# A change to a kernel

A Trainium2 kernel in raw Bass. Each change is traced through the code before it is run; then its result is given, and at the end why.

## The inputs

From the reference program:

~~~python
D_MODEL = 1024
BATCH = 1
SEQ = 256
DEPTH = 1
DEC_BATCH = 8
DEC_SEQ = 1
PAST_LEN = 2048
PAGE_SIZE = 128
N_META = 16
CONV_WIDTH = 31
D_CONV = D_MODEL
N_RET_HEADS = 4
RET_DK = D_MODEL // N_RET_HEADS
RET_DV = 2 * RET_DK
D_QK = N_RET_HEADS * RET_DK
D_V = N_RET_HEADS * RET_DV
CHUNK = 128
ROPE_BASE = 10000.0
N_GROUPS = 4
EXPERTS_PER_GROUP = 4
N_EXPERTS = N_GROUPS * EXPERTS_PER_GROUP
TOP_K_INNER = 2
D_EXPERT = D_MODEL // 2
EPS = 1e-6
D_IN = 2 * D_CONV + 2 * D_QK + 2 * D_V + 2 * D_MODEL
kernel_name = 'hybrid_conv_retention_hmoe_step'
_drawn_inputs = setup_inputs
def setup_inputs(seed: int = 0) -> dict:
    key = jax.random.key(seed)
    ks = jax.random.split(key, 32)
    def nrm(k, shape, scale):
        return jax.random.normal(k, shape, jnp.float32) * scale
    L = DEPTH
    return {
        'x_prompt': nrm(ks[0], (BATCH, SEQ, D_MODEL), 1.0),
        'x_sample': nrm(ks[1], (DEC_BATCH, DEC_SEQ, D_MODEL), 1.0),
        'state_ret': nrm(ks[2], (L, DEC_BATCH, N_RET_HEADS, RET_DK, RET_DV), 0.5),
        'state_conv': nrm(ks[3], (L, DEC_BATCH, CONV_WIDTH - 1, D_CONV), 0.5),
        'meta_tokens': nrm(ks[4], (N_META, D_MODEL), 1.0),
        'norm_mix_g': 1.0 + nrm(ks[5], (L, D_MODEL), 0.02),
        'w_in': nrm(ks[6], (L, D_MODEL, D_IN), D_MODEL ** -0.5),
        'b_gates': nrm(ks[7], (L, 2 * D_MODEL), 0.02),
        'conv_w': nrm(ks[8], (L, CONV_WIDTH, D_CONV), CONV_WIDTH ** -0.5),
        'conv_b': nrm(ks[9], (L, D_CONV), 0.02),
        'conv_ln_g': 1.0 + nrm(ks[10], (L, D_CONV), 0.02),
        'conv_ln_b': nrm(ks[11], (L, D_CONV), 0.02),
        'w_conv_out': nrm(ks[12], (L, D_CONV, D_MODEL), D_CONV ** -0.5),
        'ret_gn_g': 1.0 + nrm(ks[13], (L, D_V), 0.02),
        'w_ret_out': nrm(ks[14], (L, D_V, D_MODEL), D_V ** -0.5),
        'w_o': nrm(ks[15], (L, D_MODEL, D_MODEL), D_MODEL ** -0.5),
        'norm_ffn_g': 1.0 + nrm(ks[16], (L, D_MODEL), 0.02),
        'w_coarse': nrm(ks[17], (L, D_MODEL, N_GROUPS), D_MODEL ** -0.5),
        'b_coarse': nrm(ks[18], (L, N_GROUPS), 0.01),
        'w_fine': nrm(ks[19], (L, D_MODEL, N_EXPERTS), D_MODEL ** -0.5),
        'b_fine': nrm(ks[20], (L, N_EXPERTS), 0.01),
        'w_gate_e': nrm(ks[21], (L, N_EXPERTS, D_MODEL, D_EXPERT), D_MODEL ** -0.5),
        'w_up_e': nrm(ks[22], (L, N_EXPERTS, D_MODEL, D_EXPERT), D_MODEL ** -0.5),
        'w_down_e': nrm(ks[23], (L, N_EXPERTS, D_EXPERT, D_MODEL), D_EXPERT ** -0.5),
        'norm_final_g': 1.0 + nrm(ks[24], (D_MODEL,), 0.02),
    }
def setup_inputs(seed=0):
    import zlib
    import numpy as np
    out = dict(_drawn_inputs(seed))
    spreads = {}
    factors = {'b_gates': 8.0,
     'conv_ln_g': 19.187,
     'conv_ln_b': 18.75,
     'ret_gn_g': 21.54,
     'b_coarse': 22.365,
     'b_fine': 31.529,
     'norm_final_g': 7.822,
     'norm_ffn_g': 5.113}
    for name, (base, spread) in spreads.items():
        noise = np.random.default_rng([zlib.crc32(name.encode()), seed]).standard_normal(out[name].shape)
        drawn = base * np.exp(spread * noise) if base else spread * noise
        out[name] = __import__('jax').numpy.asarray(drawn.astype(out[name].dtype))
    for name, factor in factors.items():
        out[name] = (out[name] * factor).astype(out[name].dtype)
    return out
~~~

## The kernel

This version passes the check below. Parts that the changes do not touch are left out, as marked.

~~~python
import concourse.bass as bass
from concourse import mybir
from contextlib import ExitStack
import numpy as np
D = 1024
KT = D // 128
SEQ, NMETA, NSAMP = 256, 16, 8
TP = NMETA + SEQ
T = TP + NSAMP
TOKENS = [(0, 128), (128, 128), (256, T - 256)]
NH, DK, DV = 4, 256, 512
ET = NH * DV // 128
# ... lines 13 to 20 left out
N = T - NMETA
MT = [(0, 128), (128, 128), (256, N - 256)]
ROUNDS = -(-N // CAP)
BANKS = 7
WS = 3
RS = 5
# ... lines 27 to 32 stand in the diff
                  ("norm_ffn", 8), ("norm_final", 8)):
    PAR[_name] = _n
    _n += _k
# ... lines 36 to 38 left out
for _name, _k in (("ident", 128), ("eps", 1), ("cos", T), ("sin", T), ("mask", NH * TP), ("kdecay", 3 * NH),
# ... lines 40 to 79 left out
def constants():
# ... lines 81 to 84 left out
    half = DK // 2
# ... lines 86 to 94 left out
    for tt, (t0, n) in enumerate(TOKENS):
# ... lines 96 to 103 left out
UNITS = []
# ... lines 105 to 111 left out
NMIX = len(UNITS)
# ... lines 113 to 122 left out
FIRST = {}
# ... lines 124 to 162 left out
def _tiles():
    add = TILES.append
    for f in range(KT):
        add((("xt", f), "D"))
    for w in range(NMIX):
# ... lines 168 to 180 left out
        if GLU <= w < EXTRA_END:
# ... lines 182 to 196 left out
            if k >= 6 and (k - 6) % 4 == 0 and k <= 18:
                add((("gm", (k - 6) // 4), "D"))
            if k >= 7 and (k - 7) % 4 == 0 and k <= 19:
# ... lines 200 to 216 stand in the diff
        for hf in range(2):
            add((("xp", 0, hf, r), "D"))
        for e in range(NE + 1):
# ... lines 220 to 223 left out
            if e + 1 < NE:
                for hf in range(2):
                    add((("xp", e + 1, hf, r), "D"))
# ... lines 227 to 245 left out
def build(nc, A, W, L, H2, YD, C, C2, O):
    f32, f32r = mybir.dt.float32, mybir.dt.float32r
    ALU, ACT, AX = mybir.AluOpType, mybir.ActivationFunctionType, mybir.AxisListType
    ctx = ExitStack()
    with ctx:
        def sb(name, shape, dt=f32):
            return ctx.enter_context(nc.sbuf_tensor(name, shape, dt))
        def sem(name):
            return ctx.enter_context(nc.semaphore(name))
        con = sb("con", [128, NCON])
        vec = sb("vec", [128, NVEC])
        ssq = sb("ssq", [128, 3])
        std = sb("std", [128, 3])
        warm = sb("warm", [1, 8])
        xT = sb("xT", [128, KT, N])
        raw = [sb(f"raw{i}", [128, 2048]) for i in range(WS)]
        w_hi = sb("w_hi", [128, WS, 1024], f32r)
        w_lo = sb("w_lo", [128, WS, 1024], f32r)
        sg = sb("sg", [128, 2, T])
        rstd = sb("rstd", [128, T])
# ... lines 266 to 272 stand in the diff
        with ExitStack() as mx:
            def mo(sets):
                out, most = {}, 0
# ... lines 276 to 282 left out
                mx.enter_context(nc.sbuf_tensor(f"hold_{s[0][0]}", [128, most // 4], f32))
# ... lines 284 to 303 left out
        with ExitStack() as me:
            def mt(name, shape, dt=f32):
                return me.enter_context(nc.sbuf_tensor(name, shape, dt))
# ... lines 307 to 317 left out
            t_f, sgm, aT_hi, aT_lo, lg, lg0, rt, o12, member, prod, V_, posc, most, A_ = early
# ... lines 319 to 326 left out
            xk = mt("xk", [128, 3, D])
            mcon = mt("mcon", [128, NMCON])
            Y = mt("Y", [128, 2, D])
            xg = mt("xg", [128, 2, D])
        with ExitStack() as me:
            me.enter_context(nc.sbuf_tensor("over_early", [128, n_early // 4], f32))
            h2 = me.enter_context(nc.sbuf_tensor("h2", [128, 3, D], f32))
# ... lines 334 to 338 left out
        g_b = Y[:, 0, :]
# ... lines 340 to 352 left out
        ident = cst("ident")
# ... lines 354 to 362 left out
        x_in = [sem(f"x_in{i}") for i in range(3)]
        ident_in, con_in, vec_in, sc_in, xT_in = (sem(n) for n in ("ident_in", "con_in", "vec_in", "sc_in", "xT_in"))
        table_ready, std0_ready, xs_ready = sem("table_ready"), sem("std0_ready"), sem("xs_ready")
        raw_in = [sem(f"raw_in{i}") for i in range(RS)]
        S_in = [sem(f"S_in{i}") for i in range(2)]
        S_stored = [sem(f"S_stored{i}") for i in range(2)]
        Sp_stored = [sem(f"Sp_stored{i}") for i in range(2)]
        rows_stored, y_stored = sem("rows_stored"), sem("y_stored")
        hi_ready, lo_ready = sem("hi_ready"), sem("lo_ready")
        tile_ready = sem("tile_ready")
        act_freed, dve_freed = sem("act_freed"), sem("dve_freed")
        act_chain, dve_chain = sem("act_chain"), sem("dve_chain")
        S_used, S_scaled = sem("S_used"), sem("S_scaled")
        sig_ready, sq_ready, h_ready, hhi_ready, hlo_ready = (sem(n) for n in ("sig_ready", "sq_ready", "h_ready", "hhi_ready", "hlo_ready"))
        qk_ready, qm_ready, oc_ready, osq_ready, std_ready = (sem(n) for n in ("qk_ready", "qm_ready", "oc_ready", "osq_ready", "std_ready"))
        y_ready, yhi_ready, ylo_ready = sem("y_ready"), sem("yhi_ready"), sem("ylo_ready")
        m_ready, mhi_ready, mlo_ready = sem("m_ready"), sem("mhi_ready"), sem("mlo_ready")
        cc_ready, csq_ready, cz_ready, chi_ready, clo_ready, csig_ready = (sem(n) for n in ("cc_ready", "csq_ready", "cz_ready", "chi_ready", "clo_ready", "csig_ready"))
        conv_step, osb_ready, rot_ready, x2_ready = sem("conv_step"), sem("osb_ready"), sem("rot_ready"), sem("x2_ready")
        ex_ready, d_ready, member_ready, pos_ready = (sem(n) for n in ("ex_ready", "d_ready", "member_ready", "pos_ready"))
        ssq_ready, std2_ready, wrg_ready, h2_ready, A_ready = (sem(n) for n in (
            "ssq_ready", "std2_ready", "wrg_ready", "h2_ready", "A_ready"))
# ... lines 385 to 390 stand in the diff
        yy_in = [sem(f"yy_in{i}") for i in range(3)]
        gf_in = sem("gf_in")
        fin_t, fin_y, fin_ssq, fin_std, fin_h = (sem(n) for n in ("fin_t", "fin_y", "fin_ssq", "fin_std", "fin_h"))
        def bank(name):
            return banks[TILE[name][0] % BANKS]
        def seen(e, name):
            e.wait_ge(tile_ready, TILE[name][0] + 1)
        def evacuated(e, name):
            _, f, k = TILE[name]
            e.wait_ge(act_freed if f == "A" else dve_freed, k)
# ... lines 401 to 448 left out
        def _(sp):
            for tt, (t0, nt) in enumerate(TOKENS):
                sp.dma_start(x_tok[0:nt, tt, :], L["tokens"][t0:t0 + nt]).then_inc(x_in[tt], 16)
            def load_weights(c):
                before = RAW_BEFORE[c]
                if before is None and c >= NCM:
                    sp.wait_ge(clo_ready, KT)
                elif before is not None:
                    if before < NCM:
                        sp.wait_ge(lo_ready, 2 * before + 2)
                    else:
                        sp.wait_ge(chunk_lo, before - NCM + 1)
                src = W[c if c < NCM else NCM + (c - NCM) % NCE]
                sp.dma_start(raw[raw_slot(c)][:, :], src).then_inc(raw_in[raw_slot(c)], 16)
# ... lines 463 to 469 stand in the diff
            dve_is_done(sp)
            def more(r):
                for c in range(NCM + r * NCE, NCM + (r + 1) * NCE):
                    load_weights(c)
            later_rounds(sp, more)
        @block.gpsimd
        def _(pool):
# ... lines 477 to 493 left out
            pool.dma_start(xT[:, :, :], L["tokens_t"]).then_inc(xT_in, 16)
            for s in range(16):
                if s >= 1 and s <= NH:
                    h = s - 1
                    for dt in range(2):
                        evacuated(pool, ("S", h, dt))
# ... lines 500 to 505 left out
            evacuated(pool, ("ut", 1))
            ut = utok[0:PAD + NSAMP, :, :].rearrange("p a b -> p (a b)")
            pool.dma_start(O["conv_prompt"][0, 0], ut[0:PAD, :]).then_inc(rows_stored, 16)
            pool.dma_start(O["conv_sample"][0, :, CW - 2, :], ut[PAD:PAD + NSAMP, :]).then_inc(rows_stored, 16)
            pool.wait_ge(rows_stored, 16 * 3)
            pool.wait_ge(clo_ready, KT)
            pool.dma_start(mcon[:, :], C2).then_inc(mcon_in, 16)
# ... lines 513 to 518 stand in the diff
                pool.indirect_dma_start(xg[:, e % 2, :], None, H2, bass.IndirectOffsetOnAxis(ap=idx[:, e:e + 1], axis=0),
                                        bounds_check=N - 1, oob_is_err=False).then_inc(xg_in[e % 2], 16)
            def scatter(e, rd):
                evacuated(pool, ("dn", e, 1, rd))
                pool.indirect_dma_start(YD, bass.IndirectOffsetOnAxis(ap=idx[:, NE + e:NE + e + 1], axis=0), Y[:, e % 2, :], None,
                                        bounds_check=2 * N - 1, oob_is_err=False).then_inc(y_out[e % 2], 16)
            def experts_pool(rd):
# ... lines 526 to 528 left out
                for e in range(NE + 2):
                    if e + 2 < NE:
                        seen(pool, ("xp", e, 1, rd))
# ... lines 532 to 540 left out
        def _(act):
            n = {"chain": 0}
            def link(ins):
                n["chain"] += 1
                ins.then_inc(act_chain, 1)
                act.wait_ge(act_chain, n["chain"])
            def hi(w):
                if w >= NMIX:
# ... lines 549 to 553 left out
                act.activation(part_view(w_hi, w), raw_view(w), ACT.Copy).then_inc(hi_ready, 1)
            def hi_chunk(k):
                c = NCM + k
                act.wait_ge(raw_in[raw_slot(c)], 16 * RAW_COUNT[c])
# ... lines 558 to 571 stand in the diff
            act.dma_start(vec[:, :], L["vectors"]).then_inc(vec_in, 16)
            act.wait_ge(table_ready, 1)
            act.activation(warm[:, 0:1], std[0:1, 0:1], ACT.Sqrt)
            act.wait_ge(ident_in, 16)
            for tt, (t0, nt) in enumerate(TOKENS):
                act.wait_ge(x_in[tt], 16)
                link(act.activation(xs_tok[0:nt, tt, :], x_tok[0:nt, tt, :], ACT.Square, accum_out=ssq[0:nt, tt:tt + 1]))
                act.activation(std[0:nt, tt:tt + 1], ssq[0:nt, tt:tt + 1], ACT.Sqrt, scale=1.0 / D,
# ... lines 580 to 583 left out
            for f in range(KT):
                seen(act, ("xt", f))
                act.activation(h_hi[:, f, :], bank(("xt", f))[:, 0:T], ACT.Copy,
                               scale=par[:, PAR["norm_mix"] + f:PAR["norm_mix"] + f + 1]).then_inc(hhi_ready, 1)
            hi(1)
            for w in range(NMIX):
                s, i = UNITS[w]
                hi(w + 2)
                if w > GRET and w <= GRET + 16:
                    f = w - 1 - GRET
                    act.wait_ge(y_ready, f + 1)
                    act.activation(on_hi[:, f, :], oT[:, f, :], ACT.Copy).then_inc(yhi_ready, 1)
                if w > FIRST["cout"] and w <= FIRST["cout"] + 8:
                    f = w - 1 - FIRST["cout"]
                    act.wait_ge(m_ready, f + 1)
                    act.activation(m_hi[:, f, :], yb[:, f, :], ACT.Copy).then_inc(mhi_ready, 1)
                if s in ("q", "k"):
# ... lines 601 to 604 left out
                    free(act.activation(qk[:, p % 2, i % 2, :], bank(("m", w))[:, 0:T], ACT.Copy,
                                        scale=1.0 if s == "q" else DK ** -0.5))
# ... lines 607 to 616 left out
                if s == "gret":
# ... lines 618 to 621 left out
                    act.activation(sg[:, g % 2, :], bank(("m", w))[:, 0:T], ACT.Sigmoid).then_inc(sig_ready, 1)
# ... lines 623 to 639 left out
                if GLU <= w < EXTRA_END:
# ... lines 641 to 643 left out
                    if k < NH:
                        for tt in range(3):
# ... lines 646 to 651 left out
                            ins = act.activation(k_tok[0:nt, k % 2, tt, :], bank(nm)[0:nt, col:col + DK], ACT.Copy,
                                                 scale=kdecay[0:nt, tt, k:k + 1])
# ... lines 654 to 678 left out
                    if k >= 6 and (k - 6) % 4 == 0 and k <= 18:
# ... lines 680 to 683 left out
                        act.activation(gsq[:, :, :], oT[:, 4 * h:4 * h + 4, :], ACT.Square).then_inc(osq_ready, 1)
# ... lines 685 to 697 left out
                if GLU - 1 <= w < GRET - 1:
# ... lines 699 to 701 left out
                    act.activation(v, v, ACT.Copy, scale=GAMMA[s2 // 4]).then_inc(S_scaled, 1)
                if w == FIRST["cout"] - 4:
# ... lines 704 to 706 left out
                    act.activation(ln_sq[:, :, :], conv[:, :, :], ACT.Square).then_inc(csq_ready, 1)
# ... lines 708 to 710 left out
                if w == FIRST["cout"] - 2:
                    act.wait_ge(cz_ready, 1)
                    for f in range(KT):
                        g = par[:, PAR["ln_g"] + f:PAR["ln_g"] + f + 1]
                        b = par[:, PAR["ln_b"] + f:PAR["ln_b"] + f + 1]
                        act.activation(ln_sq[:, f, :], conv[:, f, :], ACT.Sigmoid, scale=g, bias=b).then_inc(csig_ready, 1)
                if w == FIRST["cout"] - 1:
                    for f in range(KT):
                        act.wait_ge(cz_ready, 2 + f)
                        act.activation(c_hi[:, f, :], conv[:, f, :], ACT.Copy).then_inc(chi_ready, 1)
                if w == FIRST["wo"] + 4:
                    hi_chunk(0)
                if w == FIRST["wo"] + 5:
# ... lines 724 to 735 stand in the diff
            act.activation(rt[:, :, 8:9], rt[:, :, 8:9], ACT.Exp).then_inc(d_ready, 1)
            act.activation(warm[:, 4:5], eps[0:1, :], ACT.Sigmoid)
            def x_parts(e, rd):
                for hf in range(2):
                    seen(act, ("xp", e, hf, rd))
                    act.activation(x_hi[:, e % 2, 4 * hf:4 * hf + 4, :],
                                   bank(("xp", e, hf, rd))[:, :].rearrange("p (k c) -> p k c", k=4), ACT.Copy).then_inc(xhi_ready, 1)
            def experts_act(rd):
# ... lines 744 to 752 left out
                for e in range(NE + 1):
                    g = n_e + e
                    if e < NE:
# ... lines 756 to 760 left out
                        act.activation(sgm[:, e % 2, :], bank(("hg", e, rd))[:, :], ACT.Sigmoid).then_inc(sg2_ready, 1)
                    if e > 0:
# ... lines 763 to 765 left out
                        act.activation(aT_hi[:, :, :], bank(("tr", e - 1, rd))[:, :].rearrange("p (k c) -> p k c", k=4),
                                       ACT.Copy).then_inc(aThi_ready, 1)
# ... lines 768 to 783 left out
        def _(dve):
            n = {"chain": 0, "conv": 0, "u": -1}
            def link(ins):
                n["chain"] += 1
                ins.then_inc(dve_chain, 1)
                dve.wait_ge(dve_chain, n["chain"])
            def free(ins):
                ins.then_inc(dve_freed, 1)
            def lo(w):
                if w >= NMIX:
                    return
                dve.wait_ge(hi_ready, w + 1)
                dve.tensor_tensor(part_view(w_lo, w), raw_view(w), part_view(w_hi, w).bitcast(f32), ALU.subtract).then_inc(lo_ready, 1)
            def lo_chunk(k):
# ... lines 798 to 807 stand in the diff
                    convs += [(2 * p, t), (2 * p + 1, t)]
            def conv_steps(k):
                for _ in range(k):
# ... lines 811 to 819 left out
                    if t == 0:
                        dve.tensor_scalar(out, src, w_t, par[:, PAR["conv_b"] + f:PAR["conv_b"] + f + 1],
                                          ALU.mult, ALU.add).then_inc(conv_step, 1)
# ... lines 823 to 829 left out
            for tt, (t0, nt) in enumerate(TOKENS):
                dve.wait_ge(std0_ready, tt + 1)
                link(dve.reciprocal(std[0:nt, tt:tt + 1], std[0:nt, tt:tt + 1]))
                dve.tensor_scalar(xs_tok[0:nt, tt, :], x_tok[0:nt, tt, :], std[0:nt, tt:tt + 1], None, ALU.mult).then_inc(xs_ready, 1)
# ... lines 834 to 841 left out
            dve.tensor_tensor(wrg[:, :, :], wr, par[:, PAR["norm_ffn"]:PAR["norm_ffn"] + KT].rearrange("p (k a) -> p k a", a=1)
                              .broadcast_to([128, KT, 20]), ALU.mult).then_inc(wrg_ready, 1)
# ... lines 844 to 846 left out
            for w in range(NMIX):
# ... lines 848 to 872 left out
                if s == "gret":
# ... lines 874 to 881 left out
                    dve.scalar_tensor_tensor(out=oT[:, i, :], in0=oT[:, i, :], scalar=g, in1=tg[:, i % 2, :],
                                             op0=ALU.mult, op1=ALU.mult).then_inc(y_ready, 1)
                if s == "gate_b":
                    evacuated(dve, ("m", FIRST["ret"] + 2 * i + 1))
                    dve.wait_ge(sig_ready, 16 + i + 1)
                    free(dve.tensor_tensor(yb[:, i, :], yb[:, i, :], sg[:, i % 2, :], ALU.mult))
                if s == "cout":
                    seen(dve, ("m", w))
                    evacuated(dve, ("m", FIRST["gate_a"] + i))
                    free(dve.tensor_tensor(ga[:, i, :], bank(("m", w))[:, 0:T], ga[:, i, :], ALU.mult))
                    evacuated(dve, ("m", w))
                    dve.tensor_tensor(yb[:, i, :], yb[:, i, :], ga[:, i, :], ALU.add).then_inc(m_ready, 1)
                if s == "wo":
# ... lines 895 to 913 stand in the diff
                if w in (6, 7):
                    if w == 6:
                        dve.wait_ge(sc_in, 16)
                    for f in range(4 * (w - 6), 4 * (w - 6) + 4):
                        wb = cw[:, f:f + 1, 0:CW - 1].broadcast_to([128, NSAMP, CW - 1])
                        v = stT[:, f, :].rearrange("p (b t) -> p b t", b=NSAMP)
                        last = dve.tensor_tensor(v, v, wb, ALU.mult)
                    link(last)
                    sl = slice(4 * (w - 6), 4 * (w - 6) + 4)
                    link(dve.tensor_reduce(out=csamp[:, sl, :], in_=stT[:, sl, :].rearrange("p f (b t) -> p f b t", b=NSAMP),
                                      axis=AX.X, op=ALU.add))
# ... lines 925 to 943 left out
                if GLU <= w < EXTRA_END:
# ... lines 945 to 973 left out
                    if k >= 7 and (k - 7) % 4 == 0 and k <= 19:
# ... lines 975 to 980 left out
                        dve.tensor_tensor(v, v, rb, ALU.mult).then_inc(std_ready, 1)
# ... lines 982 to 993 left out
                if w == FIRST["cout"] - 3:
                    evacuated(dve, ("lv",))
                    link(dve.reciprocal(rstd[:, :], rstd[:, :]))
                    rb = rstd[:, :].rearrange("p (a t) -> p a t", a=1).broadcast_to([128, KT, T])
                    dve.wait_ge(csq_ready, 1)
                    dve.tensor_tensor(conv[:, :, :], conv[:, :, :], rb, ALU.mult).then_inc(cz_ready, 1)
                    dve.wait_ge(cz_ready, 1)
                if w == FIRST["cout"] - 1:
                    for f in range(KT):
                        g = par[:, PAR["ln_g"] + f:PAR["ln_g"] + f + 1]
                        b = par[:, PAR["ln_b"] + f:PAR["ln_b"] + f + 1]
                        dve.wait_ge(csig_ready, f + 1)
                        link(dve.tensor_scalar(conv[:, f, :], conv[:, f, :], g, b, ALU.mult, ALU.add))
                        dve.tensor_tensor(conv[:, f, :], conv[:, f, :], ln_sq[:, f, :], ALU.mult).then_inc(cz_ready, 1)
# ... lines 1008 to 1022 stand in the diff
            rank4, rank16 = (mcon[:, MCON[f"rank{n}"]:MCON[f"rank{n}"] + n].rearrange("p (a k) -> p a k", a=1).broadcast_to([128, 3, n])
                             for n in (4, 16))
            L4, F16 = lg[:, :, 0:4], lg[:, :, 4:20]
# ... lines 1026 to 1028 left out
            def first_max(out, src, high, rank, n):
                link(dve.tensor_tensor(tmp[:, :, 0:n], src, high.broadcast_to([128, 3, n]), ALU.is_equal))
                link(dve.tensor_tensor(tmp[:, :, 0:n], tmp[:, :, 0:n], rank, ALU.mult))
                link(dve.tensor_reduce(out=top, in_=tmp[:, :, 0:n], axis=AX.X, op=ALU.max))
                link(dve.tensor_tensor(out, tmp[:, :, 0:n], top.broadcast_to([128, 3, n]), ALU.is_equal))
            link(dve.tensor_reduce(out=v1, in_=L4, axis=AX.X, op=ALU.max))
            dve.tensor_tensor(ex, L4, v1.broadcast_to([128, 3, 4]), ALU.subtract).then_inc(ex_ready, 1)
            first_max(og, L4, v1, rank4, 4)
            link(dve.tensor_scalar(og, og, -1.0, 3.0e38, ALU.add, ALU.mult))
            link(dve.tensor_tensor(sel.rearrange("p t (g i) -> p t g i", g=4), F16.rearrange("p t (g i) -> p t g i", g=4),
                                   og.rearrange("p t (g a) -> p t g a", a=1).broadcast_to([128, 3, 4, 4]), ALU.add))
            link(dve.tensor_reduce(out=v1, in_=sel, axis=AX.X, op=ALU.max))
            first_max(o1, sel, v1, rank16, 16)
            link(dve.scalar_tensor_tensor(out=sel, in0=o1, scalar=-3.0e38, in1=sel, op0=ALU.mult, op1=ALU.add))
            link(dve.tensor_reduce(out=v2, in_=sel, axis=AX.X, op=ALU.max))
            first_max(o2, sel, v2, rank16, 16)
# ... lines 1045 to 1053 stand in the diff
                    dve.tensor_tensor(V_[:, c, :, v, :], o12[:, c, :, :],
                                      rows[:, c, v, :].rearrange("p (t a) -> p t a", a=1).broadcast_to([128, 3, NE]), ALU.mult)
            seen(dve, ("pos",))
            b = bank(("pos",))
            psrc = b[:, 0:3 * NE].rearrange("p (t e) -> p t e", t=3)
            for c in range(2):
                dve.tensor_tensor(prod[:, c, 0:2, :], psrc[:, 0:2, :], o12[:, c, 0:2, :], ALU.mult)
                ins = dve.tensor_tensor(prod[0:8, c, 2, :], psrc[0:8, 2, :], o12[0:8, c, 2, :], ALU.mult)
            link(ins)
            free(dve.tensor_reduce(out=most[:, 0:1], in_=b[:, 3 * NE:4 * NE], axis=AX.X, op=ALU.max))
            link(dve.tensor_reduce(out=posc[:, :, :], in_=prod[:, :, :, :], axis=AX.X, op=ALU.add))
# ... lines 1065 to 1093 left out
                    free(dve.tensor_tensor(x_lo[:, e % 2, sl, :], bank(("xp", e, hf, rd))[:, :].rearrange("p (k c) -> p k c", k=4),
                                           x_hi[:, e % 2, sl, :].bitcast(f32), ALU.subtract))
# ... lines 1096 to 1134 left out
        def _(pe):
            at = {"i": 0}
            def opened(name):
                i = TILE[name][0]
                assert i == at["i"], (name, TILES[at["i"]])
                at["i"] += 1
                if i >= BANKS:
                    evacuated(pe, TILES[i - BANKS][0])
                return banks[i % BANKS]
            def done(ins):
                ins.then_inc(tile_ready, 1)
            def passes(out, w, ks, x_hi, x_lo, k0=0, m=None, first=True, last=True):
                hi, lo = part_view(w_hi, w), part_view(w_lo, w)
                cols = slice(0, 128) if m is None else slice(m * 128, (m + 1) * 128)
                for k in range(ks):
                    for j, (a, b) in enumerate(((hi, x_hi), (hi, x_lo), (lo, x_hi))):
# ... lines 1151 to 1154 left out
            for f in range(KT):
                b = opened(("xt", f))
                for tt, (t0, nt) in enumerate(TOKENS):
# ... lines 1158 to 1175 stand in the diff
                evacuated(pe, ("vb", s, 1))
                if s % 4 == 0 and h >= 1:
                    pe.wait_ge(osb_ready, h)
# ... lines 1179 to 1185 left out
            for w in range(NMIX):
# ... lines 1187 to 1201 left out
                else:
# ... lines 1203 to 1207 left out
                    if s == "wo":
                        xh, xl = m_hi, m_lo
                        if i == 0:
                            pe.wait_ge(mlo_ready, KT)
                    b = opened(("m", w))
                    if s == "wo":
# ... lines 1214 to 1222 stand in the diff
                    b = opened(("vt", j))
                    for tt, (t0, nt) in enumerate(TOKENS):
                        ins = pe.transpose(b[0:nt, tt * 128:tt * 128 + 128], vT[:, j % 2, t0:t0 + nt], ident)
                    done(ins)
                if GLU <= w < EXTRA_END:
                    k = w - GLU
                    if k < NH:
                        h = k
                        pe.wait_ge(rot_ready, 8)
                        b = opened(("score", h))
                        col = 0
                        for t0, nt in ((0, 128), (128, 128), (256, 16)):
# ... lines 1235 to 1303 left out
                    if k in (20, 21):
# ... lines 1305 to 1307 left out
                        for f in range(4):
                            ins = pe.transpose(b[0:PAD + NSAMP, f * 128:(f + 1) * 128], u[:, 4 * q + f, TP:UW], ident)
                        done(ins)
                if w == FIRST["cout"] - 4:
                    pe.wait_ge(conv_step, KT * CW + 1)
                    b = opened(("lm",))
# ... lines 1314 to 1316 left out
                if w == FIRST["cout"] - 3:
                    pe.wait_ge(csq_ready, 1)
                    b = opened(("lv",))
                    for f in range(KT):
# ... lines 1321 to 1327 stand in the diff
            before, ones = mcon[:, MCON["before"]:MCON["before"] + 128], mcon[:, MCON["ones"]:MCON["ones"] + 128]
            for tt, (_, nt) in enumerate(MT):
                for k in range(tt + 1):
                    nk = MT[k][1]
                    lhs = before if k == tt else ones
                    pe.matmul(b[0:nt, tt * NE:(tt + 1) * NE], lhs[0:nk, 0:nt], member[0:nk, k, :], start=k == 0, stop=k == tt)
            for k, (_, nk) in enumerate(MT):
                ins = pe.matmul(b[:, 3 * NE:4 * NE], ones[0:nk, :], member[0:nk, k, :], start=k == 0, stop=k == 2)
            done(ins)
            def find(rd):
                pe.wait_ge(A_ready, rd + 1)
                b = opened(("idx", rd))
# ... lines 1340 to 1344 left out
            def to_features(e, rd):
                pe.wait_ge(xg_in[e % 2], 16 * ((rd * NE + e) // 2 + 1))
                for hf in range(2):
                    b = opened(("xp", e, hf, rd))
                    for f in range(4):
                        at_f = (4 * hf + f) * 128
                        ins = pe.transpose(b[:, f * 128:(f + 1) * 128], xg[:, e % 2, at_f:at_f + 128], ident)
                    done(ins)
            def stream(out, chunk, rd, xh, xl, first, last):
# ... lines 1354 to 1356 left out
                for kk in range(4):
                    for j, (a, b) in enumerate(((xh, hi), (xl, hi), (xh, lo))):
                        ins = pe.matmul(out, a[:, kk, :], b[:, kk, :], start=first and kk == 0 and j == 0,
                                        stop=last and kk == 3 and j == 2)
                return ins
            def experts_pe(rd):
                find(rd)
# ... lines 1364 to 1372 stand in the diff
                                ins.then_inc(half_used, 1)
                        done(ins)
                    if e > 0:
                        evacuated(pe, ("hu", e - 1, rd))
                        b = opened(("tr", e - 1, rd))
                        for k in range(4):
                            ins = pe.transpose(b[:, k * 128:(k + 1) * 128], t_f[:, (e - 1) % 2, k * 128:(k + 1) * 128], ident)
# ... lines 1380 to 1382 left out
                    if e < NE:
                        b = opened(("hu", e, rd))
# ... lines 1385 to 1399 left out
        with nc.Block() as block_2:
            @block_2.scalar
            def _(act):
# ... lines 1403 to 1405 left out
                for tt, (t0, nt) in enumerate(MT):
                    act.wait_ge(fin_t, 2 * tt + 2)
                    act.activation(yy[0:nt, tt, 0, :], yt[0:nt, tt, :], ACT.Square, accum_out=ssq2[0:nt, tt, 0:1]).then_inc(fin_ssq, 1)
# ... lines 1409 to 1412 left out
            def _(dve):
                for tt, (t0, nt) in enumerate(MT):
                    dve.wait_ge(yy_in[tt], 16)
                    dve.scalar_tensor_tensor(out=yt[0:nt, tt, :], in0=yy[0:nt, tt, 0, :], scalar=wts[0:nt, 0, tt:tt + 1], in1=xk[0:nt, tt, :],
                                             op0=ALU.mult, op1=ALU.add).then_inc(fin_t, 1)
                    dve.wait_ge(fin_t, 2 * tt + 1)
                    dve.scalar_tensor_tensor(out=yt[0:nt, tt, :], in0=yy[0:nt, tt, 1, :], scalar=wts[0:nt, 1, tt:tt + 1], in1=yt[0:nt, tt, :],
                                             op0=ALU.mult, op1=ALU.add).then_inc(fin_t, 1)
                dve.wait_ge(gf_in, 16)
                for tt, (t0, nt) in enumerate(MT):
                    dve.wait_ge(fin_std, tt + 1)
                    dve.reciprocal(rs2[0:nt, tt:tt + 1], rs2[0:nt, tt:tt + 1]).then_inc(fin_h, 1)
                    dve.wait_ge(fin_h, 2 * tt + 1)
                    dve.scalar_tensor_tensor(out=yt[0:nt, tt, :], in0=yt[0:nt, tt, :], scalar=rs2[0:nt, tt:tt + 1], in1=gf_b[0:nt, :],
                                             op0=ALU.mult, op1=ALU.mult).then_inc(fin_h, 1)
            @block_2.sync
            def _(sp):
                sp.dma_start(yy[:, 0, :, :], YD[0:256, :].rearrange("(t c) d -> t c d", c=2)).then_inc(yy_in[0], 16)
                sp.dma_start(yy[0:8, 2, :, :], YD[512:2 * N, :].rearrange("(t c) d -> t c d", c=2)).then_inc(yy_in[2], 16)
                for tt in range(2):
                    sp.wait_ge(fin_h, 2 * tt + 2)
                    sp.dma_start(O["y_prompt"][0, tt * 128:(tt + 1) * 128], yt[:, tt, :]).then_inc(y_stored, 16)
                sp.wait_ge(fin_h, 6)
                sp.dma_start(O["y_sample"][:, 0, :], yt[0:8, 2, :]).then_inc(y_stored, 16)
                sp.wait_ge(y_stored, 16 * 3)
                for i in range(2):
                    sp.wait_ge(S_stored[i], 16 * 16)
                    sp.wait_ge(Sp_stored[i], 16 * NH)
# ... lines 1441 to 1480 left out
~~~

## The check

Each version is built for the chip and then run in the instruction-level simulator with its race detector on. The run must end, and the outputs must be finite and agree with the reference within bounds. A version can fail by a data race, a semaphore race, a deadlock, NaN or inf, wrong values, a read of memory that it has not written, or a refusal by the build. The simulator fills memory that was never written with NaN and refuses most reads of bytes that still belong to an earlier tile. The race detector takes semaphore waits and drains, with what follows from them, as order. Queue order serves between TensorE's matmuls and transposes, except in the row-tile case below; on another engine it does not order a compute instruction's write after an earlier compute instruction's read, whatever the distance. It also counts as data races, when nothing orders them, two engines on one PSUM bank and 32-partition quadrant, reads included; two matmuls from different row tiles of one tiling mode into one bank and quadrant; and two Pool instructions in which different Q7 cores both read or both write the same 16 partitions, the cores being counted from each operand's start partition. A wait on an engine's compute instruction covers its earlier compute instructions. Most reads of SBUF or PSUM bytes last written under another tensor's name are refused, padding included.

## Change 1, to the kernel above

~~~diff
--- before.py
+++ after.py
@@ -27,6 +27,7 @@
 ES = 4
 LOOK = 3
 ABSENT = 2048
+PARTS = [(0, 4), (4, 6), (6, 8)]
 PAR = {}
 _n = 0
 for _name, _k in (("norm_mix", 8), ("b_gates", 16), ("conv_b", 8), ("ln_g", 8), ("ln_b", 8), ("gn_g", 16),
@@ -200,17 +201,20 @@
                 add((("gv", (k - 7) // 4), "A"))
             if k in (20, 21):
                 add((("ut", k - 20), "A"))
+        if w in (FIRST["wo"] + 4, NMIX - 2):
+            for tt in range(3):
+                add((("xk", int(w == NMIX - 2), tt), "D"))
         if w == FIRST["wo"] + 4:
-            for tt in range(3):
-                add((("xk", 0, tt), "D"))
             add((("lg", 0), "D"))
+        if w == NMIX - 2:
+            add((("lg", 1), "D"))
         if w == FIRST["cout"] - 4:
             add((("lm",), "D"))
         if w == FIRST["cout"] - 3:
             add((("lv",), "A"))
     for tt in range(3):
-        add((("xk", 1, tt), "D"))
-    add((("lg", 1), "D"))
+        add((("xk", 2, tt), "D"))
+    add((("lg", 2), "D"))
     add((("pos",), "D"))
     for r in range(ROUNDS):
         add((("idx", r), "D"))
@@ -266,7 +270,7 @@
         idx = sb("idx", [128, 2 * NE], mybir.dt.int32)
         most_i = sb("most_i", [128, 1], mybir.dt.int32)
         wts = sb("wts", [128, 2, 3])
-        ssq2 = sb("ssq2", [128, 3, 2])
+        ssq2 = sb("ssq2", [128, 3, 3])
         rs2 = sb("rs2", [128, 3])
         wrg = sb("wrg", [128, KT, 20])
         mixer = [("v_tok", [128, 3, NH * DV], f32), ("k_tok", [128, 2, 3, DK], f32), ("P", [128, 432], f32), ("osb", [128, DV], f32)]
@@ -385,6 +389,7 @@
         idx_ready, half_used, xhi_ready, aThi_ready, sg2_ready = (sem(n) for n in (
             "idx_ready", "half_used", "xhi_ready", "aThi_ready", "sg2_ready"))
         chunk_hi, chunk_lo = sem("chunk_hi"), sem("chunk_lo")
+        rs_ready, hs_ready, hsamp_ready = sem("rs_ready"), sem("hs_ready"), sem("hsamp_ready")
         h2_out, mcon_in, g_in, zero_ready = sem("h2_out"), sem("mcon_in"), sem("g_in"), sem("zero_ready")
         xg_in = [sem(f"xg_in{i}") for i in range(2)]
         y_out = [sem(f"y_out{i}") for i in range(2)]
@@ -463,7 +468,10 @@
             for c in range(NCM + RS):
                 load_weights(c)
             for tt, (t0, nt) in enumerate(MT):
-                sp.wait_ge(h2_ready, tt + 1)
+                if tt == 2:
+                    sp.wait_ge(hsamp_ready, 1)
+                else:
+                    sp.wait_ge(h2_ready, tt + 1)
                 sp.dma_start(H2[t0:t0 + nt, :], h2[0:nt, tt, :]).then_inc(h2_out, 16)
             for c in range(NCM + RS, NCM + NCE):
                 load_weights(c)
@@ -513,6 +521,10 @@
             pool.dma_start(g_b, L["norm_ffn"]).then_inc(g_in, 16)
             for i in range(2):
                 pool.memset(xg[:, i, :], 0.0).then_inc(zero_ready, 1)
+            pool.wait_ge(g_in, 16)
+            for tt in range(2):
+                pool.wait_ge(hs_ready, tt + 1)
+                pool.tensor_tensor(h2[:, tt, :], h2[:, tt, :], g_b, ALU.mult).then_inc(h2_ready, 1)
             pool.wait_ge(zero_ready, 2)
             pool.wait_ge(h2_out, 16 * 3)
             def gather(e, rd):
@@ -558,14 +570,15 @@
                 ring_free(act, k)
                 act.activation(ring_view(ring_hi, k), raw[raw_slot(c)][:, :].rearrange("p (k n) -> p k n", k=4),
                                ACT.Copy).then_inc(chunk_hi, 1)
-            def squares(half):
+            def squares(part):
+                f0, f1 = PARTS[part]
                 for tt, (t0, nt) in enumerate(MT):
-                    evacuated(act, ("xk", half, tt))
-                    n_sq = 3 * half + tt
+                    evacuated(act, ("xk", part, tt))
+                    n_sq = 3 * part + tt
                     if n_sq >= 2:
                         act.wait_ge(ssq_ready, n_sq - 1)
-                    act.activation(sgm[0:nt, n_sq % 2, :], xk[0:nt, tt, half * 512:(half + 1) * 512], ACT.Square,
-                                   accum_out=ssq2[0:nt, tt, half:half + 1]).then_inc(ssq_ready, 1)
+                    act.activation(sgm[0:nt, n_sq % 2, 0:(f1 - f0) * 128], xk[0:nt, tt, f0 * 128:f1 * 128], ACT.Square,
+                                   accum_out=ssq2[0:nt, tt, part:part + 1]).then_inc(ssq_ready, 1)
             def free(ins):
                 ins.then_inc(act_freed, 1)
             act.dma_start(con[:, 0:FIRST_CON], C[:, 0:FIRST_CON]).then_inc(ident_in, 16)
@@ -724,12 +737,16 @@
                     squares(0)
                     hi_chunk(1)
                 if w == NMIX - 1:
+                    squares(1)
                     hi_chunk(2)
             act.activation(warm[:, 1:2], eps[0:1, :], ACT.Sqrt)
-            squares(1)
+            squares(2)
             act.wait_ge(std2_ready, 1)
             act.activation(rs2[:, :], rs2[:, :], ACT.Sqrt, scale=1.0 / D, bias=eps).then_inc(std2_ready, 1)
             act.activation(warm[:, 3:4], eps[0:1, :], ACT.Exp)
+            act.wait_ge(rs_ready, 1)
+            for tt in range(2):
+                act.activation(h2[:, tt, :], xk[:, tt, :], ACT.Copy, scale=rs2[:, tt:tt + 1]).then_inc(hs_ready, 1)
             act.wait_ge(ex_ready, 1)
             act.activation(rt[:, :, 0:4], rt[:, :, 0:4], ACT.Exp).then_inc(ex_ready, 1)
             act.wait_ge(d_ready, 1)
@@ -798,10 +815,17 @@
                 dve.wait_ge(chunk_hi, k + 1)
                 dve.tensor_tensor(ring_view(ring_lo, k), raw[raw_slot(NCM + k)][:, :].rearrange("p (k n) -> p k n", k=4),
                                   ring_view(ring_hi, k).bitcast(f32), ALU.subtract).then_inc(chunk_lo, 1)
-            def by_token(half):
+            def by_token(part):
+                f0, f1 = PARTS[part]
                 for tt, (t0, nt) in enumerate(MT):
-                    seen(dve, ("xk", half, tt))
-                    free(dve.tensor_copy(xk[0:nt, tt, half * 512:(half + 1) * 512], bank(("xk", half, tt))[0:nt, :]))
+                    seen(dve, ("xk", part, tt))
+                    free(dve.tensor_copy(xk[0:nt, tt, f0 * 128:f1 * 128], bank(("xk", part, tt))[0:nt, 0:(f1 - f0) * 128]))
+            def logits(part):
+                seen(dve, ("lg", part))
+                b = bank(("lg", part))
+                dve.tensor_tensor(lg[:, 0:2, :], b[:, 0:40].rearrange("p (t n) -> p t n", t=2), lg[:, 0:2, :], ALU.add)
+                free(dve.tensor_tensor(lg[0:8, 2, :], b[0:8, 40:60], lg[0:8, 2, :], ALU.add))
+                evacuated(dve, ("lg", part))
             convs = []
             for p in range(4):
                 for t in range(CW):
@@ -895,19 +919,16 @@
                     if i == 0:
                         dve.wait_ge(xT_in, 16)
                     if w == NMIX - 1:
+                        by_token(1)
+                        logits(1)
                         lo_chunk(2)
                     seen(dve, ("m", w))
                     free(dve.tensor_tensor(xT[:, i, :], bank(("m", w))[:, 0:N], xT[:, i, :], ALU.add))
                     if i == 4:
                         by_token(0)
-                        dve.memset(lg0[:, :, :], 0.0)
                         dve.memset(prod[:, :, :, :], 0.0)
                         link(dve.memset(lg[:, :, :], 0.0))
-                        seen(dve, ("lg", 0))
-                        b = bank(("lg", 0))
-                        dve.tensor_copy(lg0[:, 0:2, :], b[:, 0:40].rearrange("p (t n) -> p t n", t=2))
-                        free(dve.tensor_copy(lg0[0:8, 2, :], b[0:8, 40:60]))
-                        evacuated(dve, ("lg", 0))
+                        logits(0)
                         lo_chunk(0)
                     if i == 5:
                         lo_chunk(1)
@@ -1008,15 +1029,13 @@
                     for f in range(KT):
                         dve.wait_ge(chi_ready, f + 1)
                         dve.tensor_tensor(c_lo[:, f, :], conv[:, f, :], c_hi[:, f, :].bitcast(f32), ALU.subtract).then_inc(clo_ready, 1)
-            by_token(1)
-            dve.wait_ge(ssq_ready, 6)
-            dve.tensor_tensor(rs2[:, :], ssq2[:, :, 0], ssq2[:, :, 1], ALU.add).then_inc(std2_ready, 1)
-            seen(dve, ("lg", 1))
-            b = bank(("lg", 1))
-            dve.tensor_tensor(lg[:, 0:2, :], b[:, 0:40].rearrange("p (t n) -> p t n", t=2), lg0[:, 0:2, :], ALU.add)
-            free(dve.tensor_tensor(lg[0:8, 2, :], b[0:8, 40:60], lg0[0:8, 2, :], ALU.add))
+            by_token(2)
+            logits(2)
+            dve.wait_ge(ssq_ready, 9)
+            dve.tensor_reduce(out=rs2[:, :], in_=ssq2[:, :, :], axis=AX.X, op=ALU.add).then_inc(std2_ready, 1)
             dve.wait_ge(std2_ready, 2)
-            link(dve.reciprocal(rs2[:, :], rs2[:, :]))
+            dve.reciprocal(rs2[:, :], rs2[:, :]).then_inc(rs_ready, 1)
+            dve.wait_ge(rs_ready, 1)
             link(dve.tensor_tensor(lg[:, :, :], lg[:, :, :], rs2[:, :].rearrange("p (t a) -> p t a", a=1).broadcast_to([128, 3, 20]), ALU.mult))
             link(dve.tensor_tensor(lg[:, :, :], lg[:, :, :], br.rearrange("p (a n) -> p a n", a=1).broadcast_to([128, 3, 20]), ALU.add))
             dve.wait_ge(mcon_in, 16)
@@ -1045,9 +1064,8 @@
             dve.tensor_tensor(member[:, :, :], o1, o2, ALU.add).then_inc(member_ready, 1)
             dve.tensor_tensor(dd, v2, v1, ALU.subtract).then_inc(d_ready, 1)
             dve.wait_ge(g_in, 16)
-            for tt, (t0, nt) in enumerate(MT):
-                dve.scalar_tensor_tensor(out=h2[0:nt, tt, :], in0=xk[0:nt, tt, :], scalar=rs2[0:nt, tt:tt + 1], in1=g_b[0:nt, :],
-                                         op0=ALU.mult, op1=ALU.mult).then_inc(h2_ready, 1)
+            dve.scalar_tensor_tensor(out=h2[0:8, 2, :], in0=xk[0:8, 2, :], scalar=rs2[0:8, 2:3], in1=g_b[0:8, :],
+                                     op0=ALU.mult, op1=ALU.mult).then_inc(hsamp_ready, 1)
             rows = mcon[:, MCON["rows"]:MCON["rows"] + 12].rearrange("p (c v t) -> p c v t", c=2, v=2)
             for c in range(2):
                 for v in range(2):
@@ -1158,18 +1176,19 @@
                     pe.wait_ge(xs_ready, tt + 1)
                     ins = pe.transpose(b[:, t0:t0 + nt], xs_tok[0:nt, tt, f * 128:(f + 1) * 128], ident[0:nt, 0:nt])
                 done(ins)
-            def to_tokens(half):
+            def to_tokens(part):
+                f0, f1 = PARTS[part]
                 for tt, (t0, nt) in enumerate(MT):
-                    b = opened(("xk", half, tt))
-                    for f in range(4):
-                        ins = pe.transpose(b[0:nt, f * 128:(f + 1) * 128], xT[:, 4 * half + f, t0:t0 + nt], ident)
+                    b = opened(("xk", part, tt))
+                    for f in range(f0, f1):
+                        ins = pe.transpose(b[0:nt, (f - f0) * 128:(f - f0 + 1) * 128], xT[:, f, t0:t0 + nt], ident)
                     done(ins)
                 pe.wait_ge(wrg_ready, 1)
-                b = opened(("lg", half))
+                b = opened(("lg", part))
                 for tt, (t0, nt) in enumerate(MT):
-                    for f in range(4):
-                        ins = pe.matmul(b[0:nt, tt * 20:tt * 20 + 20], xT[:, 4 * half + f, t0:t0 + nt], wrg[:, 4 * half + f, :],
-                                        start=f == 0, stop=f == 3)
+                    for f in range(f0, f1):
+                        ins = pe.matmul(b[0:nt, tt * 20:tt * 20 + 20], xT[:, f, t0:t0 + nt], wrg[:, f, :],
+                                        start=f == f0, stop=f == f1 - 1)
                 done(ins)
             def samp_o(s):
                 h = s // 4
@@ -1214,9 +1233,9 @@
                         done(passes(b[:, 0:N], w, 8, xh[:, :, NMETA:T], xl[:, :, NMETA:T]))
                     else:
                         done(passes(b[:, 0:T], w, 8, xh, xl))
-                if w == FIRST["wo"] + 4:
+                if w in (FIRST["wo"] + 4, NMIX - 2):
                     evacuated(pe, ("m", w - 1))
-                    to_tokens(0)
+                    to_tokens(int(w == NMIX - 2))
                 if FIRST["v"] < w <= FIRST["v"] + 16:
                     j = w - 1 - FIRST["v"]
                     evacuated(pe, ("m", w - 1))
@@ -1321,7 +1340,7 @@
                         ins = pe.matmul(b[:, 0:T], cst("mean_d"), ln_sq[:, f, :], start=f == 0, stop=f == KT - 1)
                     done(ins)
             evacuated(pe, ("m", NMIX - 1))
-            to_tokens(1)
+            to_tokens(2)
             pe.wait_ge(member_ready, 1)
             pe.wait_ge(mcon_in, 16)
             b = opened(("pos",))
@@ -1364,9 +1383,9 @@
                 to_features(0, rd)
                 for e in range(NE + 1):
                     if e < NE:
-                        evacuated(pe, ("xp", e, 1, rd))
                         b = opened(("hg", e, rd))
                         for i in range(2):
+                            evacuated(pe, ("xp", e, i, rd))
                             ins = stream(b[:, :], ("g", e, i), rd, x_hi[:, e % 2, 4 * i:4 * i + 4], x_lo[:, e % 2, 4 * i:4 * i + 4],
                                          i == 0, i == 1)
                             if i == 0:
~~~

### Trace

1. The diff, hunk by hunk.
- `PARTS` splits features as 0–3, 4–5, 6–7.
- `_tiles` adds xk/lg tiles for part 1 at `NMIX - 2` and renames the tail to part 2.
- `ssq2` becomes [128,3,3].
- New semaphores are `rs_ready`, `hs_ready`, `hsamp_ready`.
- SP waits on `h2_ready` 1 and 2, then on `hsamp_ready` 1.
- Pool multiplies h2 tiles 0 and 1 by `g_b`.
- ACT: `squares(part)` has three calls, and scaled copies xk→h2 are added.
- DVE: `by_token(part)`, accumulating `logits(part)`, a three-way sum, and h2 for the sample rows only.
- PE: `to_tokens(part)`, and per-half waits before `hg`.

2. Does PE open tiles in the TILES order? At w = wo+4, PE opens m, then xk0×3, lg0. At w = NMIX-2 = wo+6, it opens m(wo+6), then `to_tokens(int(True))`: xk1×3, lg1. After the loop it opens xk2×3, lg2, pos. The list adds the same names in that order: xk before lg at both w, and the last set after the loop. The assert in `opened` holds. The lm and lv conditions concern cout and do not fall between.

3. Do DVE frees follow the same order? At w = wo+6, DVE frees m(wo+6). At w = wo+7, `by_token(1)` frees three, `logits(1)` frees one, then m(wo+7) is freed. The tail frees xk2×3 and lg2. These match the counts computed for "D" tiles. Part 0 comes after m(wo+4), as in the list. Every `evacuated` count therefore names the right instruction.

4. Is xT complete for each part? PE waits `evacuated(pe, ("m", w - 1))`. At wo+4 this covers xT[0..3]. At wo+6 it covers m(wo+5), hence xT[4] and xT[5], exactly `range(4, 6)`. The tail waits m(wo+7), covering 6 and 7. DVE can write only xT[6] while part 1 is read. No overlap.

5. Shapes and start flags. Part 1 writes b[0:nt, 0:256], and DVE copies `0:(f1 - f0) * 128` = 256 columns to xk[512:768]. Part 2 goes to xk[768:1024]. The logits use start at f==f0 (4, then 6) and stop at 5, then 7. The three token groups run one after another on disjoint columns, each closed before the next opens, so `first_mm` clearing bits does not lose a partial sum, as the Trainium skill's PSUM page describes.

6. Can the bank ring deadlock? With seven banks, opening lg1 needs a tile seven earlier to be freed, at or before m(wo+4). DVE frees those without needing a later PE tile: `lo_chunk(0)` and `lo_chunk(1)` wait for ACT's `hi_chunk`. ACT at wo+5 does `squares(0)`, which needs xk0 only. At NMIX-1, ACT's `squares(1)` needs the xk1 frees, which DVE issues before `lo_chunk(2)`; `hi_chunk(2)` follows. No cycle.

7. `sgm` reuse and sums. n_sq runs 0..8. For 3 the wait is ssq_ready ≥ 2, which covers user 1 of slot 1; for 8 it is ≥ 7, which covers user 6 of slot 0. Nine increments result, and DVE waits 9. `tensor_reduce` then reads ssq2 on all partitions, including rows 8–127 of tile 2 that no square writes. The old add read the same rows, so an initializer must exist in the omitted lines; its slice for the new third column is not printed, and no verdict is drawn from it.

8. Logits accumulation. `link(dve.memset(lg...))` completes before `logits(0)` reads lg. Each `logits` ends with `evacuated(dve, ("lg", part))`, which waits for the last add and covers the earlier one. Thus part 1 reads finished part 0, and the later rs2 multiply reads finished part 2. Tile 2 rows 8–127 remain zero. One PSUM input per instruction is legal. `lg0` is no longer used, and no printed line reads it.

9. rs2 path. DVE's reduce increments std2_ready to 1, ACT's Sqrt to 2, and DVE's reciprocal increments rs_ready to 1. DVE waits for that itself before its multiply. ACT waits rs_ready 1 and reads xk tiles 0 and 1 plus rs2; `by_token(0..2)` precede on DVE and are covered by the wait. No later printed write touches rs2 in the mixer block.

10. h2 handoff. ACT increments hs_ready to 1 and 2. Pool waits each, multiplies in place, and increments h2_ready. Each Q7 core touches its own partitions, and SBUF operands are legal on Pool. SP waits the matching count for tiles 0 and 1. DVE writes h2[0:8,2] and SP waits hsamp_ready. Each semaphore has one incrementing engine. Pool waits g_in before reading g_b.

11. Is g_b, which is Y slot 0, overwritten while Pool reads it? Expert output to Y needs gathered rows. Gather is issued after `pool.wait_ge(h2_out, 16 * 3)`, and those stores need h2_ready 2, so Pool has finished. The same chain protects h2 from expert buffers filled from gathered rows.

12. Is ACT's h2 write earlier than some old guard? The DVE write used to come after mcon_in and g_in, which follow `pool.wait_ge(rows_stored, 16 * 3)`; ACT now has only rs_ready, which DVE raises before its mcon_in wait. Two of the DMAs behind rows_stored read utok. If utok shared bytes with h2, the order would be lost. PE and DVE uses of mixer buffers remain covered through rs_ready. The placement of utok is in omitted lines, so no overlap is shown and this stays a risk only.

13. Does the earlier xk write meet live mixer data? Columns 512:768 of tiles 0 and 1 lie between ranges that `by_token(0)` already writes during wo. Tile 2's range sits between such a range and mcon, if the tensors follow in allocation order; Pool loads mcon after clo_ready. The 2 KiB gap is smaller than an [8×280] fp32 buffer. No conflict is visible.

14. Expert half waits. For i=0, PE waits for xp(e,0), whose free is DVE's x_lo subtraction, itself reading ACT's x_hi half 0. For i=1, it waits for xp(e,1) before its stream. Each stream reads only its own half, `4 * i:4 * i + 4`. Both frees precede hg in tile order.

15. Deadlock in the tail: ACT copies h2 before waiting ex_ready. DVE's increments of ex_ready do not depend on the copies. Pool needs g_in and hs_ready, SP needs Pool and DVE, and none waits on gather. It closes.

16. The forecast is a pass. The riskiest new access is ACT's write of h2; `act.wait_ge(rs_ready, 1)` orders it after DVE and the PE work DVE waited on. The remaining doubts are the unseen utok placement and the initialized width of ssq2.

Verdict before the run: it passes the check (chance of passing: 73 in 100).

### Result

The version passed the check. It also gave the right result on a Trainium2 chip.

## Why change 1 passed

A near version deadlocked:

~~~text
DeadlockException: Deadlock detected!
simulate(): machine quiescent with 7 timeline(s) still parked — deadlock:
  Core 0: DVE waits for an instruction of its own.
  The program has branches, so an instruction said to be still to come may never run.
  Core 0: DVE is stuck at I-5123 (EventSemaphore, just before kernel.py:816): dve_freed (Sem128) is 120 and must be >= 121. DVE I-5126 (TensorTensor, kernel.py:926) would add 1, but comes 2 instructions after this wait, on the same engine; 248 more instructions would add to it.
[cut]
~~~

From that version to this one:

~~~diff
--- before.py
+++ after.py
@@ -28,5 +28,5 @@
 LOOK = 3
 ABSENT = 2048
-PARTS = [(0, 4), (4, 7), (7, 8)]
+PARTS = [(0, 4), (4, 6), (6, 8)]
 PAR = {}
 _n = 0
@@ -202,10 +202,10 @@
             if k in (20, 21):
                 add((("ut", k - 20), "A"))
-        if w in (FIRST["wo"] + 4, NMIX - 1):
+        if w in (FIRST["wo"] + 4, NMIX - 2):
             for tt in range(3):
-                add((("xk", int(w == NMIX - 1), tt), "D"))
+                add((("xk", int(w == NMIX - 2), tt), "D"))
         if w == FIRST["wo"] + 4:
             add((("lg", 0), "D"))
-        if w == NMIX - 1:
+        if w == NMIX - 2:
             add((("lg", 1), "D"))
         if w == FIRST["cout"] - 4:
@@ -1234,7 +1234,7 @@
                     else:
                         done(passes(b[:, 0:T], w, 8, xh, xl))
-                if w in (FIRST["wo"] + 4, NMIX - 1):
+                if w in (FIRST["wo"] + 4, NMIX - 2):
                     evacuated(pe, ("m", w - 1))
-                    to_tokens(int(w == NMIX - 1))
+                    to_tokens(int(w == NMIX - 2))
                 if FIRST["v"] < w <= FIRST["v"] + 16:
                     j = w - 1 - FIRST["v"]
~~~

The easy break is in DVE's free order. `evacuated` waits for the count that `TILE` gives a name in the tile list, so DVE must free "D" tiles in that order. In this version `_tiles` and PE place part 1 at `NMIX - 2`: m(wo+6), three xk tiles, lg1, then m(wo+7). DVE frees m(wo+6) in its own turn. At `w == NMIX - 1` it runs `by_token(1)` and `logits(1)` before the free of m(wo+7). The orders match, and `evacuated(dve, ("lg", part))` can be met.

The near version lists part 1 at `NMIX - 1`, after m(wo+7), while the DVE code still frees it before m(wo+7). The four part 1 frees then leave `dve_freed` one short of lg1's count. The message shows 120 where 121 is needed. The next increment is I-5126, a TensorTensor two instructions later on DVE, by its place likely the xT add that frees m(wo+7). DVE therefore waits for its own later instruction. The rule comes from the code and the message.

PE also reads only finished features: `evacuated(pe, ("m", w - 1))` at `NMIX - 2` covers xT[4] and xT[5], which are all of part (4, 6).

The trace in hindsight. The forecast was right. Step 3 decided it: DVE frees xk1 and lg1 before m(wo+7), as the tile list has them.

Step 6 is false where it says the tile seven before lg1 is "at or before m(wo+4)". Counting back through three xk1, m(wo+6), m(wo+5), lg0 gives xk(0, 2) as the seventh, which lies after m(wo+4). DVE frees it in `by_token(0)`, so no cycle follows.

Steps 7, 12 and 13 rested on left-out lines: the fill of `ssq2`, where utok lies, and the allocation order. The simulator run settles these for the checker, with no refused read, NaN or race; the chip gave the right result.

To carry over. When a group of tiles moves in a list whose positions give the wait counts, check that the freeing engine's code order still matches the list. Check this above all where that engine waits on its own count.
